# A change to a kernel

A Trainium2 kernel in raw Bass. Each change is traced through the code before it is run; then its result is given, and at the end why.

## The inputs

From the reference program:

~~~python
D_MODEL = 1024
BATCH = 1
SEQ = 512
DEPTH = 1
CHUNK = 64
Q_BLOCK = 128
PLE_DIM = 256
D_MIX = D_MODEL
D_ATTN = D_MIX // 2
D_CONV = D_MIX - D_ATTN
N_HEADS_A = 4
HEAD_DIM_V = D_ATTN // N_HEADS_A
HEAD_DIM_QK = HEAD_DIM_V // 2
CONV_WIDTH = 3
N_IN_PARTS = 8
D_IN = 4 * D_ATTN + 4 * D_CONV
EPS = 1e-6
SUBLN_EPS = 1e-5
DEPTH_2 = 2
N_MIXERS = 2
FOURIER_GROUPS = 4
FOURIER_GROUP_DIM = D_MODEL // FOURIER_GROUPS
RET_HEADS = 4
RET_QK_DIM = D_MODEL // RET_HEADS
RET_V_DIM = 2 * RET_QK_DIM
RET_CHUNK = 128
ROPE_BASE = 10000.0
D_FF = -(-8 * D_MODEL // (3 * 256)) * 256
_drawn_inputs = setup_inputs
def setup_inputs(seed=0):
    out = dict(first_inputs(seed))
    for name, value in second_inputs(seed + 1).items():
        if name != "x":
            out[name + "_2"] = value
    return out
def setup_inputs(seed=0):
    import zlib
    import numpy as np
    out = dict(_drawn_inputs(seed))
    spreads = {}
    factors = {'lambda_k1': 4.164,
     'lambda_q2': 4.39,
     'subln_gain': 6.354,
     'post_norm_gain': 4.275,
     'ple_norm_gain': 7.597,
     'b_ada_2': 5.312,
     'norm_mix_g_2': 44.333,
     'norm_ffn_g_2': 8.0,
     'final_norm_g_2': 8.049,
     'b_ada_final_2': 4.289}
    for name, (base, spread) in spreads.items():
        noise = np.random.default_rng([zlib.crc32(name.encode()), seed]).standard_normal(out[name].shape)
        drawn = base * np.exp(spread * noise) if base else spread * noise
        out[name] = __import__('jax').numpy.asarray(drawn.astype(out[name].dtype))
    for name, factor in factors.items():
        out[name] = (out[name] * factor).astype(out[name].dtype)
    return out
~~~

## The kernel

This version passes the check below. Parts that the changes do not touch are left out, as marked.

~~~python
import concourse.bass as bass
from concourse import mybir
from contextlib import ExitStack
P = 128
S = 512
D = 1024
KD = D // P
NH = 4
FF = 2816
FT = FF // P
NF = S // 2 + 2
HALF = (12, FT - 12)
# ... lines 13 to 28 left out
for _name, _n in (("pre", KD), ("post", KD), ("ple", KD), ("final", KD), ("subln", 1), ("conv", 3 * NH),
# ... lines 30 to 45 left out
for _name, _n in (("body", 8 * NH), ("out", 8), ("ple", 2), ("gate", 8), ("dft1", 1), ("dft2", 2), ("fout", 8),
# ... lines 47 to 53 left out
TI = {}
_c = 0
for _name, _n in (("body", 8 * NH), ("out", 8), ("ple", 8), ("gate", 8), ("dft1", 8), ("dft2", 8), ("fout", 8),
# ... lines 57 to 59 left out
    TI[_name] = _c
    _c += _n
BANK, TURN = [], []
_turns = [0] * 7
for _t in range(_c):
    BANK.append(_t % RING)
for _t in range(TI["out"], TI["up0a"]):
    BANK[_t] = (0, 1, 2, 5, 6, 3, 4)[(_t - TI["out"]) % 7]
for _name, _order in (("fout", (4, 3, 0, 1, 2, 5, 6, 4)), ("down0a", (4, 5, 0, 1, 2, 3, 4, 5)), ("down0b", (4, 5, 0, 1, 2, 3, 4, 5)),
# ... lines 69 to 74 stand in the diff
    TURN.append(_turns[_b])
    _turns[_b] += 1
AUX = {}
_c = 0
for _name, _n in (("pre", 1), ("body", 6 * NH), ("post", 1), ("ple", 1), ("four", 1), ("fshift", 1), ("edge", 1),
                  ("ffn0", 1), ("rnorm", 1),
                  ("ret", NH), ("ffn1", 1), ("final", 1)):
    AUX[_name] = _c
# ... lines 83 to 96 left out
def build(nc, W, ADA, XT, PT, COLS, DIST, ROPE, DECAY, OUT):
# ... lines 98 to 100 left out
    with ctx:
        def sb(name, shape, dt=fp32):
            return ctx.enter_context(nc.sbuf_tensor(name, shape, dt))
        def sem(name):
            return ctx.enter_context(nc.semaphore(name))
        w_raw = sb("w_raw", [P, RING, 1024])
        w_hi = sb("w_hi", [P, RING, 1024], f32r)
# ... lines 108 to 110 left out
        X = sb("X", [P, KD, S])
# ... lines 112 to 116 left out
        sqsum = sb("sqsum", [P, S])
        rinv = sb("rinv", [P, S])
        tmp = sb("tmp", [P, 2, S])
# ... lines 120 to 130 left out
        banks = ctx.enter_context(nc.psum_tensor("banks", [P, 8, 512], fp32))
        aux = banks[:, 7, :]
# ... lines 133 to 135 left out
        zero, eps6, eps5, neglam, gsub = (small[:, n:n + 1] for n in range(5))
# ... lines 137 to 151 left out
        VB, ZA, dist, bias = (area(n) for n in range(2, 6))
# ... lines 153 to 157 left out
        MIX, E = area(0, 8), area(8, 8)
        PV = scr[:, 16 * S:18 * S]
        XH, XL = b_hi, b_lo
# ... lines 161 to 165 left out
        def normed_of(m, part):
            return tmp[:, m % 2, part] if part is FRONT else banks[:, 4 + m % 2, part]
# ... lines 168 to 182 left out
        raw_in = [sem(f"raw_in{s}") for s in range(RING)]
        whi = sem("whi")
        wlo = sem("wlo")
        w_used = sem("w_used")
        ada_in = [sem(f"ada_in{s}") for s in range(ADA_RING)]
        ada_sum, ada_folded = sem("ada_sum"), sem("ada_folded")
        ada_moved, ada_made = sem("ada_moved"), sem("ada_made")
        x_in = [sem(f"x_in{m}") for m in range(KD)]
        first_in, first_hi, rest_in, start_hi = sem("first_in"), sem("first_hi"), sem("rest_in"), sem("start_hi")
        cols_in, p_in, dist_in, rope_in, dec_in = (
            sem(n) for n in ("cols_in", "p_in", "dist_in", "rope_in", "dec_in"))
        const = sem("const")
        link_s = sem("dve_link")
        tile_ready, raw_ready, z_ready = sem("tile_ready"), sem("raw_ready"), sem("z_ready")
        pre_sum = sem("pre_sum")
        bank_read = [sem(f"bank_read{b}") for b in range(7)]
        aux_ready, aux_free = sem("aux_ready"), sem("aux_free")
        sq_ready, sq_added, r_ready = sem("sq_ready"), sem("sq_added"), sem("r_ready")
        res_done = sem("res_done")
        h_ready, h_hi, a_ready = sem("h_ready"), sem("h_hi"), sem("a_ready")
        lam_in, lam_e = sem("lam_in"), sem("lam_e")
        qk_scaled, qk_high = sem("qk_scaled"), sem("qk_high")
        za_t, sc_ready, sc_read, nm_ready, ex_ready, w_ready = (
            sem(n) for n in ("za_t", "sc_ready", "sc_read", "nm_ready", "ex_ready", "w_ready"))
        o_sum_hi, o_sum_lo = sem("o_sum_hi"), sem("o_sum_lo")
        v_hi, wt_hi, pv_ready, o_copied, o_sq, o_r, o_out, mix_hi, mix_ready = (
            sem(n) for n in ("v_hi", "wt_hi", "pv_ready", "o_copied", "o_sq", "o_r", "o_out", "mix_hi",
                             "mix_ready"))
        zc_t, cv_out = sem("zc_t"), sem("cv_out")
        y_sum, y_rest, sum_hi, sum_lo = (sem(n) for n in ("y_sum", "y_rest", "sum_hi", "sum_lo"))
        p_hi, p_ready = sem("p_hi"), sem("p_ready")
        x_new, xg_hi, xg_ready, e_ready = (sem(n) for n in ("x_new", "xg_hi", "xg_ready", "e_ready"))
        gt_s, xh, xl, shift_hi, shift_ready = (
            sem(n) for n in ("gt_s", "xh", "xl", "shift_hi", "shift_ready"))
        z_hi, f_edge, f_low, f_sum, f_hi, f_ready = (
            sem(n) for n in ("z_hi", "f_edge", "f_low", "f_sum", "f_hi", "f_ready"))
        half_ready, half_read, half_sq, half_sum, half_stats, half_ln, half_r = (
            sem(n) for n in ("half_ready", "half_read", "half_sq", "half_sum", "half_stats", "half_ln", "half_r"))
        half_h, half_hi, half_a, half_scaled, half_done, fin = (
            sem(n) for n in ("half_h", "half_hi", "half_a", "half_scaled", "half_done", "fin"))
        hid_t, hid_hi, hid_ready = (sem(n) for n in ("hid_t", "hid_hi", "hid_ready"))
        signs, mid_ready, z_mirrored, z_sum, sine_done = (
            sem(n) for n in ("signs", "mid_ready", "z_mirrored", "z_sum", "sine_done"))
        x_scaled, x_done = sem("x_scaled"), sem("x_done")
# ... lines 227 to 233 stand in the diff
        def query_block(buf, b):
            rows = key_rows(buf).rearrange("p (s q) -> p s q", q=3 * P)
            return rows[:, 0:b + 1, b * P:(b + 1) * P] if b < 3 else rows[:, 1:4, 0:P]
        def key_row(s):
            return slice(7 * P, 8 * P) if s == 3 else slice(S * s, S * s + S - P * s)
        def score_at(b):
            return slice(P, 3 * P) if b == 1 else slice(0, (b + 1) * P)
        NORMS = dict(pre=0, post=1, ple=2, four=3, ffn0=4, rnorm=5, ffn1=6, final=7)
        def col(name, n=0, k=1):
            return cols[:, COL[name] + n:COL[name] + n + k]
        def added(v):
            return (0, 6, 13)[v]
        FRONT, BACK = slice(0, HT), slice(HT, S)
        front_tile = {4: TI["fout"] + 1, 6: TI["retout"], 7: TI["down1b"] + 2}
        def front_of(v, m):
            n = SPLIT[v].index(m)
# ... lines 250 to 255 stand in the diff
            eng.wait_ge(tile_ready, at("tile", t + 1 - TI["out"]))
        def wait_raw(eng, at, t):
            eng.wait_ge(raw_ready, at("tile", t + 1))
        def read_out(ins, t):
            ins.then_inc(bank_read[BANK[t]], 1)
        def wait_read(eng, at, t):
            eng.wait_ge(bank_read[BANK[t]], at("bank", TURN[t] + 1))
        flat = At()
        @block.sync
        def _(sp):
            def load_w(at, c, first=False):
                if not first:
                    sp.wait_ge(wlo, at.pieces(c - RING + 1))
                r = c + min(max(c - CH["dft2"], 0), 2)
# ... lines 270 to 313 left out
            assert pos == [CH["ple"] + 4, 5 * KD]
            until(CH["dft2"])
# ... lines 316 to 322 left out
            for done, count, part, first, last in ((half_done, 2, FRONT, 0, 2), (half_done, 4, FRONT, 2, 4),
# ... lines 324 to 328 left out
                sp.dma_start(OUT[:, first:last, part], X[:, first:last, part]).then_inc(out_done, 16)
            sp.wait_ge(out_done, 9 * 16)
# ... lines 331 to 355 left out
        def _(act):
# ... lines 357 to 364 left out
            def square(at, v, m, src):
                if m >= 3:
                    act.wait_ge(sq_added, added(v) + m - 2)
                dst = sqsum[:, :] if m == 0 else sq[:, m % 2, :]
                act.activation(dst, src, ACT.Square).then_inc(sq_ready, 1)
            def rsqrt(u, n, eps, done, at=flat):
                act.preload_act_table_set("natural_log_exp_and_others")
                act.wait_ge(aux_ready, at("aux", u + 1))
                act.activation(rinv[:, :], aux, ACT.Ln, bias=eps, scale=1.0 / n).then_inc(aux_free, 1)
                act.wait_ge(aux_free, at("aux", u + 1))
                act.activation(rinv[:, :], rinv[:, :], ACT.Exp, scale=-0.5).then_inc(done, 1)
            def vector(g):
                return lambda m: mod[:, KD * g + m:KD * g + m + 1]
            def ada_move(g, at=flat):
# ... lines 379 to 381 left out
                for b in range(4):
                    for q in range(4):
                        ins = act.activation(quads[32 * q:32 * q + 32, :, b], part[32 * b:32 * b + 32, q:32:4], ACT.Copy)
                ins.then_inc(ada_moved, 1)
            def split_squares(v):
                for n, m in enumerate(SPLIT[v]):
                    act.wait_ge(half_read, SPLIT_AT[v] + n + 1)
                    act.activation(front_of(v, m), X[:, m, FRONT], ACT.Square).then_inc(half_sq, 1)
            def back_square(v, t0, m):
                residual_made(act, v, m)
                dst = sq[:, 1, BACK] if (v, m) == (7, KD - 1) else back_of(t0 + m)
                act.activation(dst, X[:, m, BACK], ACT.Square).then_inc(sq_ready, 1)
            def front_rsqrt(v):
                act.wait_ge(half_stats, v - 3)
                act.activation(rinv[:, FRONT], aux[:, FRONT], ACT.Ln, bias=eps6, scale=1.0 / D).then_inc(half_ln, 1)
                act.wait_ge(half_ln, v - 3)
                act.activation(rinv[:, FRONT], rinv[:, FRONT], ACT.Exp, scale=-0.5).then_inc(half_r, 1)
            def back_rsqrt(u):
                act.wait_ge(aux_ready, u + 1)
                act.activation(rinv[:, BACK], aux[:, BACK], ACT.Ln, bias=eps6, scale=1.0 / D).then_inc(aux_free, 1)
                act.wait_ge(aux_free, u + 1)
                act.activation(rinv[:, BACK], rinv[:, BACK], ACT.Exp, scale=-0.5).then_inc(r_ready, 1)
            def split_norm(v, a, u, t0, shift, c):
                def hi(m, part):
                    act.activation(a_hi[:, m, part], normed_of(m, part), ACT.Identity,
                                   bias=shift(m)).then_inc(half_hi if part is FRONT else h_hi, 1)
# ... lines 408 to 436 left out
            act.preload_act_table_set("natural_log_exp_and_others")
# ... lines 438 to 444 left out
            for m in range(KD):
                act.wait_ge(x_in[m], 16)
                act.activation(a_hi[:, m, :], X[:, m, :], ACT.Identity, bias=zero,
                               scale=col("pre", m)).then_inc(h_hi, 1)
# ... lines 449 to 455 left out
                if m >= 3:
                    act.wait_ge(sq_added, m - 2)
                act.activation(banks[:, 4 + m % 2, :] if m else sqsum[:, :], X[:, m, :],
                               ACT.Square).then_inc(sq_ready, 1)
                if m == 5:
                    act.wait_ge(lam_in, 1)
                    act.activation(lamv, lamp, ACT.Exp).then_inc(lam_e, 1)
# ... lines 463 to 465 left out
            act.wait_ge(aux_ready, AUX["pre"] + 1)
            act.activation(RPRE, aux, ACT.Ln, bias=eps6, scale=1.0 / D).then_inc(aux_free, 1)
            act.wait_ge(aux_free, AUX["pre"] + 1)
            act.activation(RPRE, RPRE, ACT.Exp, scale=-0.5).then_inc(r_ready, 1)
            act.activation(ctanh, col("c", 0, KD), ACT.Tanh, scale=0.5).then_inc(lam_e, 1)
            t0, c0 = TI["body"], CH["body"]
            def exps(at, b):
                n = (b + 1) * P
                act.wait_ge(nm_ready, at("unit", b + 1))
                for m in range(2):
                    act.activation(SC[:, b % 2, m, 0:n], SC[:, b % 2, m, 0:n], ACT.Exp, bias=nmx[b % 2][:, m:m + 1],
                                   accum_out=rsum[b % 2][:, m:m + 1]).then_inc(ex_ready, 1)
            def weights_hi(at, b):
                n = (b + 1) * P
                act.wait_ge(aux_ready, at("aux", AUX["body"] + 1 + b + 1))
                src = aux[:, 0:min(n, 3 * P)].rearrange("p (s q) -> p s q", q=P)
                ins = act.activation(query_block(b_hi, b), src, ACT.Copy)
                if b == 3:
                    ins = act.activation(key_rows(b_hi)[:, key_row(3)], aux[:, 3 * P:S], ACT.Copy)
                ins.then_inc(wt_hi, 1)
            with act.Fori(0, NH) as i:
# ... lines 487 to 494 left out
                act.activation(tmp[:, 1, :], banks[:, 3, :], ACT.Tanh, scale=0.5).then_inc(za_t, 1)
                exps(at, 0)
                act.wait_ge(aux_ready, at("aux", AUX["body"] + 1))
# ... lines 498 to 511 left out
                act.activation(tmp[:, 1, :], banks[:, 3, :], ACT.Tanh, scale=0.5).then_inc(zc_t, 1)
                act.wait_ge(pv_ready, at("one", 1))
                act.activation(sq[:, 0, :], banks[:, 4, :], ACT.Copy).then_inc(o_copied, 1)
                act.activation(sqsum[:, :], banks[:, 4, :], ACT.Square).then_inc(o_sq, 1)
                act.wait_ge(o_sq, at("one", 1))
                act.activation(b_hi[:, 8, :], sqsum[:, :], ACT.Copy).then_inc(o_sum_hi, 1)
                act.wait_ge(cv_out, at("one", 1))
                act.activation(b_hi[:, bass.ds(i + 4, 1), :].rearrange("p a s -> p (a s)"), tmp[:, 0, :], ACT.Copy,
                               scale=0.5).then_inc(mix_hi, 1)
                split_w(at, c0 + 11)
                rsqrt(AUX["body"] + 5, P, eps5, o_r, at)
                act.wait_ge(o_out, at("one", 1))
                act.activation(b_hi[:, bass.ds(i, 1), :].rearrange("p a s -> p (a s)"), tmp[:, 0, :],
# ... lines 525 to 527 left out
            for n in range(8):
# ... lines 529 to 535 left out
                if n >= 3:
                    for m in ((0, 1, 2, 3) if n == 3 else (n,)):
                        wait_tile(act, flat, t0 + m)
                        square(flat, 1, m, banks[:, BANK[t0 + m], :])
                        if n == 3 and m == 0:
                            split_w(flat, c0 + n + 4)
            def e_tile(m):
                t = TI["ple"] + m
                wait_tile(act, flat, t)
                read_out(act.activation(E[:, m, :], banks[:, BANK[t], :], ACT.Copy), t)
            def x_high(m):
                act.wait_ge(x_new, m + 1)
# ... lines 548 to 554 stand in the diff
                x_high(m)
                if m < 4:
                    e_tile(m + 4)
                if m == 1:
                    split_w(flat, CH["ple"] + 4)
# ... lines 560 to 566 stand in the diff
                act.activation(b_hi[:, 10, :], sqsum[:, :], ACT.Copy).then_inc(sum_hi, 1)
            def residual_squares(v, t0, ms):
                for m in ms:
                    if m:
                        residual_made(act, v, m)
                    else:
                        wait_read(act, flat, t0)
                    dst = banks[:, BANK[t0 + m], :] if m else sqsum[:, :]
                    act.activation(dst, X[:, m, :], ACT.Square).then_inc(sq_ready, 1)
            def gate_tile(m):
                wait_tile(act, flat, t0 + m)
                bank = banks[:, BANK[t0 + m], :]
                act.activation(bank, bank, ACT.Tanh, scale=0.5).then_inc(gt_s, 1)
            def gate_post(m):
                act.wait_ge(x_new, KD + m + 1)
                dst = banks[:, BANK[t0 + m], :] if m else sqsum[:, :]
                act.activation(dst, X[:, m, :], ACT.Square).then_inc(sq_ready, 1)
                for dst, src in ((XH[:, m, 0:MID], X[:, m, 0:MID]), (XH[:, m, MID:S], X[:, m, S - 1:MID - 1:-1])):
                    ins = act.activation(dst, src, ACT.Identity, bias=zero, scale=gs[:, KD + m:KD + m + 1])
                if m:
                    ins.then_inc(xh, 1)
                else:
                    read_out(ins, t0)
            for n in range(8):
                if n not in (0, 1, 3, 7):
                    split_w(flat, c0 + n + 4)
                if n == 0:
                    sum_high()
                    act.activation(alternating[:, 0:NF - 2:2], ones[0:1, 0:P], ACT.Copy)
                    act.activation(alternating[:, 1:NF - 2:2], ones[0:1, 0:P], ACT.Copy, scale=-1.0)
                    act.activation(alternating[:, NF - 2:NF], ones[0:1, 0:2], ACT.Copy).then_inc(signs, 1)
                if n == 1:
                    act.activation(shift_hl[:, :, 0], mod[:, 0:KD], ACT.Copy, scale=float(S)).then_inc(shift_hi, 1)
                    act.preload_act_table_set("natural_log_exp_and_others")
                    act.wait_ge(aux_ready, AUX["ple"] + 1)
                    act.activation(rinv[:, :], aux, ACT.Ln, bias=eps6, scale=1.0 / D).then_inc(e_ln, 1)
                    act.wait_ge(e_ln, 1)
                    act.activation(aux, rinv[:, :], ACT.Exp, scale=-0.5).then_inc(r_ready, 1)
# ... lines 605 to 614 left out
            act.preload_act_table_set("natural_log_exp_and_others")
            gate_post(KD - 1)
            split_w(flat, c0 + 11)
            act.wait_ge(aux_ready, AUX["four"] + 1)
            act.activation(rcol[:, :], aux[:, 0:TB], ACT.Ln, bias=eps6, scale=1.0 / D).then_inc(aux_free, 1)
            act.wait_ge(aux_free, AUX["four"] + 1)
            act.activation(rcol[:, :], rcol[:, :], ACT.Exp, scale=-0.5).then_inc(r_ready, 1)
            act.wait_ge(r_ready, NORMS["four"] + 1)
            c0, t1 = CH["dft1"], TI["dft1"]
            def mirrored(g):
                wait_tile(act, flat, t1 + 2 * g + 1)
                src, dst = banks[:, BANK[t1 + 2 * g + 1], :], FM[:, g % 2, :]
                act.activation(dst[:, 2 * P:S], src[:, 2 * P:S], ACT.Identity, bias=zero, scale=rcol[:, 3:4])
                if g == 0:
                    act.wait_ge(mid_ready, 1)
                act.activation(dst[:, 0:2 * P], src[:, 0:2 * P], ACT.Identity, bias=zero, scale=r_mid)
                act.activation(half_hi_row[0:1, 2 * P * g:2 * P * g + P + 1], src[0:1, 0:P + 1], ACT.Identity,
                               bias=zero[0:1], scale=rcol[0:1, 2:3]).then_inc(z_mirrored, 1)
            def sums_hi(g):
                act.wait_ge(z_sum, g + 1)
                act.activation(a_hi[:, 2 * g, :], banks[:, BANK[t1 + 2 * g], :], ACT.Copy).then_inc(z_hi, 1)
            mirrored(0)
# ... lines 637 to 642 stand in the diff
            def sine_rows(g):
                t = t0 + 2 * g
                act.wait_ge(sine_done, g + 1)
                src, edge = banks[:, BANK[t], 0:NF], aux[g * P // NH:g * P // NH + 1, 0:NF]
                act.activation(FU[:, 2 * (g % 2), 0:NF], src, ACT.Copy)
                read_out(act.activation(FU[:, 2 * (g % 2) + 1, 0:NF], src, ACT.Identity, scale=flip, bias=zero), t)
                if g == 0:
                    act.wait_ge(aux_ready, AUX["edge"] + 1)
# ... lines 651 to 668 left out
            act.preload_act_table_set("natural_log_exp_and_others")
# ... lines 670 to 676 left out
            def up_body(at, c, t, j, g=None):
                for n in range(2):
# ... lines 679 to 682 left out
                    act.activation(T2[:, n, :], banks[:, BANK[t + 2 * n], :], ACT.Tanh, scale=0.5).then_inc(hid_t, 1)
# ... lines 684 to 689 left out
                    act.activation(dst, HD[:, n, :], ACT.Copy, scale=0.5).then_inc(hid_hi, 1)
            def swiglu(layer, v, t0):
                split_norm(4 + 2 * layer, 1 + 2 * layer, AUX[f"ffn{layer}"], t0, vector(6 * layer + 3),
                           CH[f"up{layer}a"])
                for part, n_hid in zip("ab", HALF):
# ... lines 695 to 720 left out
                    if part == "b":
                        act.preload_act_table_set("natural_log_exp_and_others")
# ... lines 723 to 735 left out
            split_norm(5, 2, AUX["rnorm"], TI["down0b"], vector(6), CH["ret"])
# ... lines 737 to 746 left out
            def head(at, c, t):
                for n in range(3):
                    split_w(at, c + n + 4)
                for n in range(5):
# ... lines 751 to 756 left out
                    if n:
                        act.wait_ge(v_mean, at("four", n))
                        act.activation(b_hi[:, 3 + n, :], VR[:, (n - 1) % 2, :], ACT.Identity,
                                       bias=vmean[:, n - 1:n]).then_inc(vv_hi, 1)
                split_w(at, c + 3 + 4)
                c, t = c + 4, t + 4
                def gate(n, tt):
                    wait_tile(act, at, tt)
                    act.activation(RT[:, n, :], banks[:, BANK[tt], :], ACT.Tanh, scale=0.5).then_inc(gg_t, 1)
                gate(0, t)
                for n in range(4):
                    act.wait_ge(pd, at("four", n + 1))
                    act.activation(b_hi[:, 8 + n, :], tmp[:, n % 2, :], ACT.Copy).then_inc(pd_hi, 1)
                split_w(at, c + 4)
                gate(1, t + 5)
                for n in range(4):
# ... lines 773 to 775 left out
                    act.activation(sqsum[:, :] if n == 0 else sq[:, n % 2, :], Y[:, n, :],
                                   ACT.Square).then_inc(y_sq, 1)
                split_w(at, c + 5)
                act.wait_ge(y_qs, at("three", 3))
                act.activation(b_hi[:, 4, :], sqsum[:, :], ACT.Copy).then_inc(y_sum, 1)
                rsqrt(AUX["ret"], 4 * P, eps6, y_r, at)
                gate(2, t + 10)
                def y_high(n):
                    act.wait_ge(y_f, at("four", n + 1))
                    act.activation(b_hi[:, 8 + n, :], Y[:, n, :], ACT.Copy, scale=0.5).then_inc(y_hi, 1)
# ... lines 786 to 805 left out
            act.preload_act_table_set("natural_log_exp_and_others")
# ... lines 807 to 813 left out
            def finish(m, rooted, part, done):
                act.wait_ge(rooted, m // 2 + 1)
                act.activation(X[:, m, part], X[:, m, part], ACT.Identity, bias=vector(12)(m),
                               scale=gs[:, m:m + 1]).then_inc(done, 1)
# ... lines 818 to 823 left out
            back_rsqrt(AUX["final"])
# ... lines 825 to 827 left out
            act.dma_start(OUT[:, 4, BACK], X[:, 4, BACK]).then_inc(out_done, 16)
        @block.vector
        def _(dve):
            linked = [0]
            def link(ins, at=flat):
                linked[0] += 1
                ins.then_inc(link_s, 1)
                dve.wait_ge(link_s, at("link", linked[0]))
            steps = [0]
            def ada(at=flat, k=1):
                for _ in range(k):
# ... lines 839 to 843 left out
                    if f == 0:
                        ins = dve.tensor_scalar(ada_acc[:, :], src, cact[:, 0:1], None, ALU.mult)
                    else:
                        dve.wait_ge(ada_sum, at("ada", a))
                        ins = dve.scalar_tensor_tensor(out=ada_acc[:, :], in0=src, scalar=cact[:, f:f + 1],
                                                       in1=ada_acc[:, :], op0=ALU.mult, op1=ALU.add)
                    ins.then_inc(ada_sum, 1)
# ... lines 851 to 865 left out
            def add_square(v, m):
                if m < 1:
                    return
                dve.wait_ge(sq_ready, 8 * v + m + 1)
                if m >= 2:
                    dve.wait_ge(sq_added, added(v) + m - 1)
                dve.tensor_tensor(sqsum[:, :], sqsum[:, :], sq[:, m % 2, :], ALU.add).then_inc(sq_added, 1)
# ... lines 873 to 882 left out
            def add_full(v, t0, m):
                dve.wait_ge(sq_ready, 8 * v + m + 1)
                wait_read(dve, flat, t0 + m - 1)
                read_out(dve.tensor_tensor(sqsum[:, :], sqsum[:, :], banks[:, BANK[t0 + m], :], ALU.add), t0 + m)
            def add_front(v, t0, m):
# ... lines 888 to 893 left out
                dve.tensor_tensor(sqsum[:, FRONT], sqsum[:, FRONT], front_of(v, m), ALU.add).then_inc(half_sum, 1)
            def add_back(v, t0, m):
                dve.wait_ge(sq_ready, 8 * v + m + 1)
# ... lines 897 to 906 left out
            def split_norm(name, v, a, shift, t0, g, gain_of):
                low, full = [half_h, half_hi, half_a], [h_ready, h_hi, a_ready]
                def mult(m, part):
# ... lines 910 to 913 left out
                    dve.scalar_tensor_tensor(out=normed_of(m, part), in0=X[:, m, part], scalar=gain_of(m),
                                             in1=rinv[:, part], op0=ALU.mult, op1=ALU.mult).then_inc(up, 1)
# ... lines 916 to 954 left out
                dve.wait_ge(r_ready, NORMS[name] + 1)
# ... lines 956 to 968 left out
            def residual(at, t, m, g, kept=False):
                wait_tile(dve, at, t)
                ins = dve.scalar_tensor_tensor(out=X[:, m, :], in0=banks[:, BANK[t], :],
                                               scalar=mod[:, KD * g + m:KD * g + m + 1], in1=X[:, m, :],
                                               op0=ALU.mult, op1=ALU.add)
                if kept:
                    ins.then_inc(res_done, 1)
# ... lines 976 to 986 left out
            dve.tensor_scalar(ones_r[:, :], tmp[:, 0, 0:P], 1.0, None, ALU.mult).then_inc(const, 1)
# ... lines 988 to 996 left out
            def add_raw_square(m, done):
                dve.wait_ge(sq_ready, m + 1)
                if m >= 2:
                    dve.wait_ge(sq_added, m - 1)
                dve.tensor_tensor(sqsum[:, :], sqsum[:, :], banks[:, 4 + m % 2, :], ALU.add).then_inc(done, 1)
            dve.wait_ge(first_in, 16)
            dve.tensor_copy(w_hi[:, 0, 0:HT * 2], w_raw[:, 0, 0:HT * 2]).then_inc(start_hi, 1)
            for m in range(KD):
                raw_low(m)
                if 0 < m < KD - 1:
                    add_raw_square(m, sq_added)
                if m == 3:
# ... lines 1009 to 1011 left out
                    link(dve.tensor_tensor(lt[:, 0:2, :], lc[:, 0:2, :], lc[:, 2:4, :], ALU.mult))
# ... lines 1013 to 1015 left out
            link(dve.tensor_tensor(neglam, lamv[:, 1:2], lamv[:, 0:1], ALU.subtract))
            link(dve.tensor_scalar(neglam, neglam, -LAM_INIT, None, ALU.add))
            link(dve.tensor_scalar(gsub, col("subln"), 0.5 * (1.0 - LAM_INIT), None, ALU.mult))
            link(dve.tensor_scalar(gple, col("ple", 0, KD), 0.5, None, ALU.mult))
            link(dve.memset(G[:, 0:2], 0.0))
            dve.wait_ge(r_ready, 1)
            link(dve.tensor_tensor(RPRE2, RPRE, RPRE, ALU.mult))
            dve.wait_ge(lam_e, 2)
            link(dve.tensor_scalar(ctanh, ctanh, 1.0, 0.5, ALU.add, ALU.mult))
            link(dve.tensor_tensor(cact, ctanh, col("c", 0, KD), ALU.mult))
            dve.wait_ge(dist_in, 16)
            t0 = TI["body"]
            A0 = AUX["body"]
            def softmax_a(at, b):
# ... lines 1030 to 1032 left out
                for m in range(2):
                    dve.tensor_tensor_reduce(out=SC[:, b % 2, m, 0:n], in0=banks[:, 5 + m, score_at(b)],
                                             in1=bias[:, 3 * P - P * b:S], scale=0.125, scalar=-3.0e38, op0=ALU.add,
# ... lines 1036 to 1038 left out
            def softmax_b(at, b):
                n = (b + 1) * P
                dve.wait_ge(ex_ready, at("eight", 2 * b + 2))
                link(dve.reciprocal(rrec, rsum[b % 2]), at)
                link(dve.tensor_scalar(c1[:, 0:1], rrec[:, 1:2], neglam, None, ALU.mult), at)
                if b >= 2:
                    dve.wait_ge(aux_ready, at("aux", A0 + 1 + b - 2 + 1))
                link(dve.tensor_scalar(WT[:, b % 2, 0:n], SC[:, b % 2, 0, 0:n], rrec[:, 0:1], None, ALU.mult), at)
                dve.scalar_tensor_tensor(out=WT[:, b % 2, 0:n], in0=SC[:, b % 2, 1, 0:n], scalar=c1[:, 0:1],
                                         in1=WT[:, b % 2, 0:n], op0=ALU.mult, op1=ALU.add).then_inc(w_ready, 1)
            def weights_lo(at, b):
# ... lines 1050 to 1052 left out
                ins = dve.tensor_tensor(query_block(b_lo, b), src, query_block(b_hi, b).bitcast(fp32), ALU.subtract)
                if b == 3:
                    last = key_row(3)
                    ins = dve.tensor_tensor(key_rows(b_lo)[:, last], aux[:, 3 * P:S],
                                            key_rows(b_hi)[:, last].bitcast(fp32), ALU.subtract)
                ins.then_inc(aux_free, 1)
# ... lines 1059 to 1068 left out
            with dve.Fori(0, NH) as i:
                at = At(i, chunk=8, tile=8, bank=2, aux=6, unit=4, one=1, two=2, eight=8, link=per_link,
# ... lines 1071 to 1075 left out
                link(dve.tensor_scalar(bias, dist, cols[:, bass.ds(i + COL["slope"], 1)], 8.0, ALU.mult, ALU.mult), at)
# ... lines 1077 to 1086 left out
                read_out(dve.scalar_tensor_tensor(out=ZA, in0=tmp[:, 1, :], scalar=1.0, in1=banks[:, 3, :],
# ... lines 1088 to 1090 left out
                dve.tensor_tensor(b_lo[:, 8, :], aux, b_hi[:, 8, :].bitcast(fp32), ALU.subtract).then_inc(aux_free, 1)
# ... lines 1092 to 1107 left out
                link(dve.tensor_scalar(tmp[:, 0, :], G[:, 0:S], tap[0], None, ALU.mult), at)
                for j in (1, 2):
                    link(dve.scalar_tensor_tensor(out=tmp[:, 0, :], in0=G[:, j:j + S], scalar=tap[j],
                                                  in1=tmp[:, 0, :], op0=ALU.mult, op1=ALU.add), at)
# ... lines 1112 to 1114 left out
                link(dve.tensor_tensor(tmp[:, 0, :], tmp[:, 0, :], VB, ALU.mult), at)
# ... lines 1116 to 1121 left out
                read_out(dve.scalar_tensor_tensor(out=sq[:, 1, :], in0=tmp[:, 1, :], scalar=1.0, in1=banks[:, 3, :],
                                                  op0=ALU.add, op1=ALU.mult), t0 + 7)
                wait_read(dve, at, t0 + 7)
                dve.tensor_tensor(tmp[:, 0, :], tmp[:, 0, :], sq[:, 1, :], ALU.mult).then_inc(cv_out, 1)
# ... lines 1126 to 1128 left out
                dve.scalar_tensor_tensor(out=b_lo[:, bass.ds(i + 4, 1), :].rearrange("p a s -> p (a s)"),
                                         in0=tmp[:, 0, :], scalar=0.5,
# ... lines 1131 to 1133 left out
                dve.tensor_tensor(b_lo[:, 8, :], sqsum[:, :], b_hi[:, 8, :].bitcast(fp32),
# ... lines 1135 to 1139 left out
                link(dve.tensor_tensor(tmp[:, 0, :], sq[:, 0, :], rinv[:, :], ALU.mult), at)
                dve.scalar_tensor_tensor(out=tmp[:, 0, :], in0=tmp[:, 0, :], scalar=gsub, in1=ZA,
# ... lines 1142 to 1144 left out
                dve.tensor_tensor(b_lo[:, bass.ds(i, 1), :].rearrange("p a s -> p (a s)"), tmp[:, 0, :],
# ... lines 1146 to 1153 left out
            for n in range(8):
                if n >= 3:
                    for m in ((0, 1, 2, 3) if n == 3 else (n,)):
                        dve.wait_ge(sq_ready, 8 + m + 1)
                        read_out(dve.tensor_copy(MIX[:, m, :], banks[:, BANK[t0 + m], :]), t0 + m)
                        add_square(1, m)
# ... lines 1160 to 1165 left out
                                      b_hi[:, 8:10, :].rearrange("p k s -> p (k s)").bitcast(fp32),
                                      ALU.subtract).then_inc(p_ready, 1)
            t1 = TI["ple"]
            def xg_lo(m):
                dve.wait_ge(xg_hi, m + 1)
                dve.tensor_tensor(a_lo[:, m, :], X[:, m, :], a_hi[:, m, :].bitcast(fp32),
                                  ALU.subtract).then_inc(xg_ready, 1)
# ... lines 1173 to 1186 stand in the diff
            t0 = TI["gate"]
            dve.wait_ge(r_ready, 3)
            dve.wait_ge(ada_made, NH + 1)
            scale_columns(1, col("mix", 0, KD), 1)
            for m in range(4, KD):
                wait_read(dve, flat, t1 + m)
            for m in range(KD):
                ins = dve.scalar_tensor_tensor(out=E[:, m, :], in0=E[:, m, :], scalar=gple[:, m:m + 1], in1=aux,
                                               op0=ALU.mult, op1=ALU.mult)
                ins.then_inc(*((e_ready, 1) if m < KD - 1 else (aux_free, 1)))
# ... lines 1197 to 1200 left out
            def xg_low(m):
                if m:
                    dve.wait_ge(xh, m)
                else:
                    wait_read(dve, flat, t0)
                for n, src in enumerate((X[:, m, 0:MID], X[:, m, S - 1:MID - 1:-1])):
                    part = slice(MID, S) if n else slice(0, MID)
                    ins = dve.scalar_tensor_tensor(out=XL[:, m, part], in0=src, scalar=gs[:, KD + m:KD + m + 1],
                                                   in1=XH[:, m, part].bitcast(fp32), op0=ALU.mult, op1=ALU.subtract)
                ins.then_inc(xl, 1)
            def add_gate_square(m):
                dve.wait_ge(sq_ready, 8 * 3 + m + 1)
# ... lines 1213 to 1215 left out
                if m < KD - 1:
                    read_out(dve.tensor_tensor(sqsum[:, :], sqsum[:, :], bank, ALU.add), t0 + m)
                else:
                    dve.tensor_tensor(rinv[:, 0:MID], sqsum[:, 0:MID], bank[:, 0:MID], ALU.add)
                    read_out(dve.tensor_tensor(rinv[:, MID:S], sqsum[:, S - 1:MID - 1:-1], bank[:, S - 1:MID - 1:-1],
                                               ALU.add), t0 + m)
            for m in range(KD):
                bank = banks[:, BANK[t0 + m], :]
                dve.wait_ge(gt_s, m + 1)
                dve.wait_ge(*((e_ready, m + 1) if m < KD - 1 else (aux_free, AUX["ple"] + 1)))
                link(dve.scalar_tensor_tensor(out=bank, in0=bank, scalar=1.0, in1=E[:, m, :], op0=ALU.add, op1=ALU.mult))
# ... lines 1227 to 1236 stand in the diff
            def token_pairs(g):
                dve.wait_ge(z_mirrored, g + 1)
                low, high = banks[:, BANK[td + 2 * g], :], banks[:, BANK[td + 2 * g + 1], :]
                for h in range(2):
                    for first, last, op in ((0, P + 1, ALU.add), (P + 1, 2 * P, ALU.subtract)):
                        part = slice(2 * P * h + first, 2 * P * h + last)
                        ins = dve.scalar_tensor_tensor(out=low[:, part], in0=low[:, part], scalar=rcol[:, h:h + 1],
                                                       in1=FM[:, g % 2, part], op0=ALU.mult, op1=op)
                ins.then_inc(z_sum, 1)
# ... lines 1246 to 1258 left out
            dve.wait_ge(aux_ready, AUX["fshift"] + 1)
            first, edge = (aux[:, 2 * NH * n:2 * NH * (n + 1)].rearrange("p (g n) -> p g n", n=2) for n in range(2))
            link(dve.tensor_reduce(corr[:, 0:NH], first, AX.X, ALU.add))
            link(dve.tensor_copy(corr[:, NH:2 * NH], corr[:, 0:NH]))
            dve.tensor_reduce(corr[0:1, NH:2 * NH], edge[0:1], AX.X, ALU.add).then_inc(aux_free, 1)
            dve.wait_ge(aux_free, AUX["fshift"] + 1)
            t0 = TI["dft2"]
# ... lines 1266 to 1270 left out
            for g in range(NH):
                tz, tc = t0 + 2 * g, t0 + 2 * g + 1
                zs, flipped, cs = FU[:, 2 * (g % 2), :], FU[:, 2 * (g % 2) + 1, :], banks[:, BANK[tc], :]
                A, B = FM[:, 2 * (g % 2), :], FM[:, 2 * (g % 2) + 1, :]
# ... lines 1275 to 1281 left out
                ins = dve.scalar_tensor_tensor(out=A[:, mirrored], in0=zs[:, back], scalar=but0, in1=cs[:, back],
                                               op0=ALU.mult, op1=ALU.add)
                if g == NH - 1:
                    ins.then_inc(aux_free, 1)
# ... lines 1286 to 1322 left out
            def swiglu(layer, v, a_in, with_ada, t_in, g_in):
                g0 = 6 * layer
                split_norm(f"ffn{layer}", v - 1, a_in, vector(g0 + 3), t_in, g_in, gain(2 + 2 * layer))
                for part, n_hid in zip("ab", HALF):
# ... lines 1327 to 1340 left out
                    elif with_ada:
                        n_pairs = n_hid // 4
                        began = steps[0]
                        with dve.Fori(0, n_pairs) as i:
                            at = At(i, tile=8, bank=2, hid=4, ada=8, adaslot=64, vector=1, eight=8, link=2)
# ... lines 1346 to 1389 left out
            def rotate(at, t):
# ... lines 1391 to 1394 left out
                for n in range(2):
# ... lines 1396 to 1403 left out
                    link(dve.tensor_tensor(RT[:, 1, :], x2, SIN, ALU.mult), at)
# ... lines 1405 to 1410 left out
                    link(dve.tensor_tensor(RT[:, 3, :], x2, COS, ALU.mult), at)
# ... lines 1412 to 1414 left out
            def gate(at, n, tt):
                dve.wait_ge(gg_t, at("four", n + 1))
                read_out(dve.scalar_tensor_tensor(out=GG[:, n, :], in0=RT[:, n, :], scalar=1.0,
                                                  in1=banks[:, BANK[tt], :], op0=ALU.add, op1=ALU.mult), tt)
            def head(at, t):
# ... lines 1420 to 1448 left out
                def add_sq(n):
# ... lines 1450 to 1452 left out
                    dve.tensor_tensor(sqsum[:, :], sqsum[:, :], sq[:, n % 2, :], ALU.add).then_inc(y_qs, 1)
# ... lines 1454 to 1460 left out
                dve.tensor_tensor(b_lo[:, 4, :], sqsum[:, :], b_hi[:, 4, :].bitcast(fp32), ALU.subtract).then_inc(y_rest, 1)
                def product(n, tt):
                    wait_read(dve, at, tt)
                    wait_read(dve, at, t + 6 + n)
                    link(dve.tensor_tensor(GG[:, n, :], GG[:, n, :], Y[:, n, :], ALU.mult), at)
                def normed(n):
                    dve.tensor_tensor(Y[:, n, :], GG[:, n, :], rinv[:, :], ALU.mult).then_inc(y_f, 1)
# ... lines 1468 to 1529 left out
            dve.wait_ge(r_ready, 8)
# ... lines 1531 to 1536 left out
        def _(pe):
# ... lines 1538 to 1573 left out
            def split_tiles(v, t0, ks, rhs, ready):
                kept = {}
                pe.wait_ge(aux_free, AUX[("ffn0", "rnorm", "ffn1", "final")[v - 4]])
# ... lines 1577 to 1601 left out
            def back_stats(v, t0):
# ... lines 1603 to 1605 left out
                if v == 7:
                    pe.wait_ge(sq_ready, 8 * v + KD)
                    mm = pe.matmul(aux[:, BACK], ones, sq[:, 1, BACK], start=False, stop=True)
                mm.then_inc(aux_ready, 1)
# ... lines 1610 to 1701 left out
            def stats(at, u):
                if u > 0:
                    pe.wait_ge(aux_free, at("aux", u))
                pe.matmul(aux, ones, sqsum[:, :], start=True, stop=True).then_inc(aux_ready, 1)
            def split_stats(at, u, slot):
                pe.wait_ge(aux_free, at("aux", u))
                pe.matmul(aux, ones_r[:, :], b_lo[:, slot, :], start=True, stop=False)
                pe.matmul(aux, ones_r[:, :], b_hi[:, slot, :], start=False, stop=True).then_inc(aux_ready, 1)
# ... lines 1710 to 1712 left out
            A0, t0 = AUX["body"], TI["body"]
# ... lines 1714 to 1726 left out
            def transpose_v(at):
                wait_read(pe, at, t0 + 2)
                pe.wait_ge(aux_free, at("aux", A0))
                for s in range(TB):
                    mm = pe.transpose(aux[:, s * P:(s + 1) * P], VB[:, s * P:(s + 1) * P], ident)
                mm.then_inc(aux_ready, 1)
            def transpose_w(at, b):
                pe.wait_ge(w_ready, at("unit", b + 1))
                pe.wait_ge(aux_free, at("aux", A0 + 1 + b))
                for s in range(b + 1):
                    mm = pe.transpose(aux[:, s * P:(s + 1) * P], WT[:, b % 2, s * P:(s + 1) * P], ident)
                mm.then_inc(aux_ready, 1)
            def values(at):
                pe.wait_ge(aux_free, at("aux", A0 + 2 + TB - 1))
# ... lines 1741 to 1770 left out
            def first_hook(n):
                if n == 20:
                    pe.wait_ge(pre_sum, 1)
                    stats(flat, AUX["pre"])
# ... lines 1775 to 1788 left out
            def out_hook(n):
                body_tail(last, n)
                if n == 31:
                    pe.wait_ge(aux_free, AUX["body"] + 6 * NH)
            gemm(flat, TI["out"], KD, ATT_KS, rhs_b, mix_wait, hook=out_hook)
            pe.wait_ge(p_ready, 1)
            def gemm_e(t0):
                for m in range(KD):
# ... lines 1797 to 1799 left out
                    if m == 2:
                        pe.wait_ge(sq_added, added(1) + 7)
                        stats(flat, AUX["post"])
            gemm_e(TI["ple"])
            def gate_wait(k):
                pe.wait_ge(xg_ready, k + 1)
            def gate_hook(n):
                if n == 32:
                    pe.wait_ge(sum_lo, 1)
                    split_stats(flat, AUX["ple"], 10)
            gemm(flat, TI["gate"], KD, range(KD), rhs_a, gate_wait, True, gate_hook)
            t0, c0 = TI["dft1"], CH["dft1"]
            slot = c0 % RING
            def rinv_columns():
                wait_read(pe, flat, TI["gate"] + KD - 1)
                pe.wait_ge(aux_free, AUX["four"])
                for tt in range(TB):
                    mm = pe.matmul(aux[:, tt:tt + 1], rinv[:, tt * P:(tt + 1) * P], ones[:, 0:1], start=True, stop=True)
                mm.then_inc(aux_ready, 1)
            def shift_columns():
                pe.wait_ge(shift_ready, 1)
                pe.wait_ge(aux_free, AUX["fshift"])
                for n in range(2):
                    out = aux[:, 2 * NH * n:2 * NH * (n + 1)]
                    for k in range(2):
                        f = slice(k * S + n * P, k * S + (n + 1) * P)
                        sh = shift_hl[:, k:KD:2, :]
                        pe.matmul(out, w_lo[:, slot, f], sh, start=(k == 0), stop=False)
                        mm = pe.matmul(out, w_hi[:, slot, f], sh, start=False, stop=(k == 1))
                return mm
            for g in range(NH):
                pe.wait_ge(xl, 2 * g + 2)
                for tt in range(TB):
                    t = t0 + 2 * g + tt // 2
                    if tt % 2 == 0:
                        wait_bank(flat, t)
                    for k in range(2):
                        begins = g == 0 and tt == 0 and k == 0
                        if begins:
                            pe.wait_ge(wlo, flat.pieces(c0 + 1))
                        xh_t, xl_t = (a[:, 2 * g + k, tt * P:(tt + 1) * P] for a in (XH, XL))
                        wh, wl = (w[:, slot, k * S:k * S + 2 * P] for w in (w_hi, w_lo))
                        out = banks[:, BANK[t], (tt % 2) * 2 * P:(tt % 2 + 1) * 2 * P]
                        mm = pe.matmul(out, xh_t, wl, start=(k == 0), stop=False)
                        if begins:
                            mm.then_inc(w_used, 1)
                        pe.matmul(out, xl_t, wh, start=False, stop=False)
# ... lines 1847 to 1856 stand in the diff
            def table(h, cos):
                c = c0 + cos
                if (c, h) not in begun:
                    begun.add((c, h))
                    pe.wait_ge(wlo, flat.pieces(c) + QUARTERS // 2 * (h + 1))
                w = slice(h * S, h * S + NF)
                return w_hi[:, c % RING, w], w_lo[:, c % RING, w]
# ... lines 1864 to 1893 left out
            def edge_sums():
                pe.wait_ge(aux_free, AUX["edge"])
# ... lines 1896 to 1905 left out
                middle_token(out, slice(P, P + step * (P // NH * (NH - 1)) + 1, step)).then_inc(aux_ready, 1)
# ... lines 1907 to 1947 left out
            def token_major(at, t0):
                for k in range(KD):
                    for tt in range(TB):
                        if k == 0:
                            wait_bank(at, t0 + tt)
                        if tt == 0:
                            begins, wh, wl = chunk_begins(at, S)
                        c = slice(tt * P, (tt + 1) * P)
                        out = banks[:, BANK[t0 + tt], :]
                        mm = pe.matmul(out, a_hi[:, k, c], wl, start=(k == 0), stop=False)
                        if begins and tt == 0:
# ... lines 1959 to 1963 left out
            def group_stats(at):
                pe.wait_ge(y_rest, at("one", 1))
                split_stats(at, AUX["ret"], 4)
# ... lines 1967 to 2058 left out
def tables():
# ... lines 2060 to 2062 left out
    scale = (S * 256) ** -0.5
# ... lines 2064 to 2113 left out
~~~

## The check

Each version is built for the chip and then run in the instruction-level simulator with its race detector on. The run must end, and the outputs must be finite and agree with the reference within bounds. A version can fail by a data race, a semaphore race, a deadlock, NaN or inf, wrong values, a read of memory that it has not written, or a refusal by the build. The simulator fills memory that was never written with NaN and refuses most reads of bytes that still belong to an earlier tile.

## Change 1, to the kernel above

~~~diff
--- before.py
+++ after.py
@@ -69,6 +69,7 @@
                       ("down1a", (4, 5, 0, 1, 2, 3, 4, 5)), ("down1b", (4, 5, 0, 1, 2, 3, 4, 5))):
     for _m, _b in enumerate(_order):
         BANK[TI[_name] + _m] = _b
+BANK[TI["dft1"] + 7], BANK[TI["dft2"]] = BANK[TI["dft1"] + 1], BANK[TI["dft1"]]
 for _t in range(TI["ret"], TI["up1a"]):
     BANK[_t] = (_t - TI["ret"]) % 7
 for _b in BANK:
@@ -227,7 +228,7 @@
         rot, rot_hi, rot_ready, v_mean, vv_hi, v_ready, gg_t, pd, pd_hi, y_sq, y_qs, y_r, y_f, y_hi, y_ready = (
             sem(n) for n in ("rot", "rot_hi", "rot_ready", "v_mean", "vv_hi", "v_ready", "gg_t", "pd", "pd_hi",
                              "y_sq", "y_qs", "y_r", "y_f", "y_hi", "y_ready"))
-        out_done, e_ln = sem("out_done"), sem("e_ln")
+        out_done, e_ln, post_ln = sem("out_done"), sem("e_ln"), sem("post_ln")
         block = ctx.enter_context(nc.Block())
         def key_rows(buf):
             return buf[:, 9:12, :].rearrange("p k s -> p (k s)")
@@ -250,6 +251,8 @@
             return banks[:, BANK[front_tile[v] + n] if v in front_tile else 6, FRONT]
         def back_of(t):
             return banks[:, BANK[t], BACK]
+        def embedding_square(m):
+            return banks[:, BANK[TI["ple"] + 6 + m % 2], :] if m else sqsum[:, :]
         def residual_made(eng, v, m):
             eng.wait_ge(res_done, (KD - 1) * (v - 4) + m)
         def wait_tile(eng, at, t):
@@ -548,7 +551,11 @@
                 act.activation(a_hi[:, m, :], X[:, m, :], ACT.Copy).then_inc(xg_hi, 1)
             e_tile(0)
             e_tile(1)
-            rsqrt(AUX["post"], D, eps6, r_ready)
+            act.preload_act_table_set("natural_log_exp_and_others")
+            act.wait_ge(aux_ready, AUX["post"] + 1)
+            act.activation(rinv[:, :], aux, ACT.Ln, bias=eps6, scale=1.0 / D).then_inc(post_ln, 1)
+            act.wait_ge(post_ln, 1)
+            act.activation(aux, rinv[:, :], ACT.Exp, scale=-0.5).then_inc(r_ready, 1)
             e_tile(2)
             e_tile(3)
             for m in range(KD):
@@ -560,7 +567,9 @@
                 if 4 <= m < 7:
                     split_w(flat, CH["ple"] + m + 1)
             for m in range(KD):
-                square(flat, 2, m, E[:, m, :])
+                if m >= 3:
+                    act.wait_ge(sq_added, added(2) + m - 2)
+                act.activation(embedding_square(m), E[:, m, :], ACT.Square).then_inc(sq_ready, 1)
             c0, t0 = CH["gate"], TI["gate"]
             def sum_high():
                 act.wait_ge(sq_added, added(2) + 7)
@@ -637,6 +646,7 @@
             for g in range(1, NH):
                 mirrored(g)
                 sums_hi(g - 1)
+            act.wait_ge(aux_ready, AUX["fshift"] + 1)
             split_w(flat, c0 + 4, free=True)
             sums_hi(NH - 1)
             c0, t0 = CH["dft2"], TI["dft2"]
@@ -1173,14 +1183,22 @@
             dve.wait_ge(r_ready, 2)
             for m in range(KD):
                 wait_read(dve, flat, t0 + m)
-                link(dve.tensor_tensor(tmp[:, m % 2, :], MIX[:, m, :], rinv[:, :], ALU.mult))
+                ins = dve.tensor_tensor(tmp[:, m % 2, :], MIX[:, m, :], aux, ALU.mult)
+                if m < KD - 1:
+                    link(ins)
+                else:
+                    ins.then_inc(aux_free, 1)
+                    dve.wait_ge(aux_free, AUX["post"] + 1)
                 dve.scalar_tensor_tensor(out=X[:, m, :], in0=tmp[:, m % 2, :], scalar=col("post", m), in1=X[:, m, :],
                                          op0=ALU.mult, op1=ALU.add).then_inc(x_new, 1)
                 if m:
                     xg_lo(m - 1)
             xg_lo(KD - 1)
-            for m in range(KD):
-                add_square(2, m)
+            for m in range(1, KD):
+                dve.wait_ge(sq_ready, 8 * 2 + m + 1)
+                if m >= 2:
+                    dve.wait_ge(sq_added, added(2) + m - 1)
+                dve.tensor_tensor(sqsum[:, :], sqsum[:, :], embedding_square(m), ALU.add).then_inc(sq_added, 1)
             dve.wait_ge(sum_hi, 1)
             dve.tensor_tensor(b_lo[:, 10, :], sqsum[:, :], b_hi[:, 10, :].bitcast(fp32),
                               ALU.subtract).then_inc(sum_lo, 1)
@@ -1227,10 +1245,12 @@
                 dve.tensor_tensor(X[:, m, :], X[:, m, :], bank, ALU.add).then_inc(x_new, 1)
                 if m > 1:
                     add_gate_square(m - 1)
-                if m:
+                if 0 < m < 5:
                     xg_low(m - 1)
+            xg_low(4)
             add_gate_square(KD - 1)
-            xg_low(KD - 1)
+            for m in range(5, KD):
+                xg_low(m)
             td = TI["dft1"]
             dve.wait_ge(r_ready, NORMS["four"] + 1)
             dve.tensor_tensor(r_mid, rcol[:, 2:3], but0, ALU.mult).then_inc(mid_ready, 1)
@@ -1847,10 +1867,9 @@
                         mm = pe.matmul(out, xh_t, wh, start=False, stop=(k == 1))
                     if tt % 2:
                         mm.then_inc(tile_ready, 1)
-                    if g == 3 and tt == 1:
-                        shift_columns().then_inc(aux_ready, 1)
-                if g == 1:
-                    rinv_columns()
+                    if g == 2 and tt == 1:
+                        rinv_columns()
+            shift_columns().then_inc(aux_ready, 1)
             td, t1 = t0, TI["dft2"]
             c0 = CH["dft2"]
             begun = set()
~~~

### Trace

1. Hunks in order.
- `BANK[TI["dft1"] + 7]` and `BANK[TI["dft2"]]` are reassigned, before the `TURN` loop.
- A semaphore `post_ln` is added.
- `embedding_square(m)` is added: the bank of tile ple+6 or ple+7, or `sqsum` for m = 0.
- ACT's post rsqrt becomes Ln into `rinv` (`post_ln`), then Exp into `aux`; `aux_free` no longer rises there.
- ACT's embedding squares go to PSUM instead of `sq`.
- ACT gains `wait_ge(aux_ready, AUX["fshift"] + 1)` before `split_w(flat, c0 + 4, free=True)`.
- DVE multiplies MIX by `aux`; the m = 7 multiply raises `aux_free`. Its square adds read `embedding_square(m)`.
- DVE's `xg_low` calls for m = 4..7 move later.
- PE moves `rinv_columns` into g = 2 after tt = 1, and `shift_columns` after the g loop.

2. Banks. The row `(0, 1, 2, 5, 6, 3, 4)` is indexed by `(_t - TI["out"]) % 7`, with eight tiles each for out, ple, gate, dft1 and dft2.
- ple starts at offset 8: 1,2,5,6,3,4,0,1.
- gate, offset 16: 2,5,6,3,4,0,1,2.
- dft1, offset 24: 5,6,3,4,0,1,2,5.
- dft2, offset 32: 6,3,4,0,1,2,5,6.

After the swap dft1 is 5,6,3,4,0,1,2,6 and dft2 is 5,3,4,0,1,2,5,6. Banks 5 and 6 each still get three turns in this stretch, so later turns are unchanged. `TURN` is computed afterwards, so waits and increments through `BANK`/`TURN` agree.

3. Does aux stay safe during the post norm? PE's `stats(flat, AUX["post"])` raises `aux_ready`. ACT waits for it, runs Ln into `rinv`, waits `post_ln` 1 (an explicit completion wait for the same-engine read of `rinv`), then writes `aux` with `r_ready`. DVE waits `r_ready` 2 before reading `aux`. PE's next aux write is `split_stats(flat, AUX["ple"], 10)`, which waits `aux_free` at `AUX["ple"]` = `AUX["post"] + 1`. That increment now comes from DVE's m = 7 multiply, the last aux reader. DVE completes in order, so PE cannot overwrite aux early.

4. The same increment replaces a link for m = 7: `dve.wait_ge(aux_free, AUX["post"] + 1)` guards the read of `tmp[:, 1, :]`. Can another increment meet it? PE's post stats already waited for `aux_free` at `AUX["post"]`, and the following increment belongs to the ple phase on DVE itself. Only this instruction can supply the value. `linked[0]` drops by one for both sides, as increments and waits use the same counter. Operands are legal: one PSUM input to VectorE, and an fp32 ScalarE write to PSUM.

5. Embedding squares: m = 0 to `sqsum`, odd m to bank 1 (ple+7), even m to bank 0 (ple+6). `sqsum` was last read by PE's post stats, and ACT has waited for their `aux_ready`. ACT reads ple+6 and ple+7 in `e_tile(6)` and `e_tile(7)`, both before the squares on the same FIFO queue and after `wait_tile`, so PE has finished those tiles.
- m = 1 writes bank 1, m = 2 bank 0, neither needing an add.
- m = 3 writes bank 1 after `sq_added` 13 + 1, the add of m = 1.
- m = 7 writes bank 1 after 13 + 5, the add of m = 5.

DVE adds m after `sq_ready` 16 + m + 1, and meanwhile ACT can only be in the other bank. Seven adds take `sq_added` from 13 to 20, which `sum_high` expects (`added(2) + 7`).

6. Can PE enter banks 0 or 1 during those squares? The Trainium skill's PSUM page states that two engines in one bank and quadrant at once raise a collision. `e_tile(6)` already released bank 0, so `wait_bank` alone would let gate+5 in; gate+6 likewise takes bank 1. The closing line is in `gate_hook`: `if n == 32: pe.wait_ge(sum_lo, 1)`. With eight k steps a tile, n = 32 is the start of tile 4, in bank 4; tiles 0 to 3 use 2, 5, 6, 3. The body of `gemm` is left out; gate has eight 1024-wide chunks for eight tiles over eight k, so n = 32 starts tile 4 if tiles 0 to 3 run before it. `sum_lo` follows `sum_hi`, which follows the last add, so gate+5 and gate+6 come after every square and its reader.

7. Does waiting for `sum_lo` close a cycle? It needs ACT's squares, which need E (ple tiles, already done) and `x_high`, which needs `x_new` from DVE's post loop. None of these needs gate tile 4.

8. `rinv` now holds the logarithm, read only by ACT's own Exp under `post_ln`. The ple Ln overwrites it after `aux_ready` at `AUX["ple"] + 1`, which is behind the whole post loop. The printed DVE post reader was moved to `aux`.

9. Moved `xg_low`: at loop m = 1..4 it runs 0..3, then 4, `add_gate_square(7)`, then 5, 6, 7. Eight `xl` increments remain in order. Waits are `xh` ≥ m, raised by `gate_post`, and no printed part of `gate_post` waits for `xl`. Nothing overwrites X, `gs` or XH between.

10. `rinv_columns` in g = 2: PE has waited `xl` 6, from `xg_low(5)`, which DVE issues after `add_gate_square(7)`; `wait_read` of gate+7 also covers the `rinv` writes. `aux_free` at `AUX["four"]` comes from DVE's E loop. ACT's `split_w(flat, c0 + 11)` before the rcol Ln can only need PE to have begun dft1, which takes `xl` 2 inside the DVE loop. Nothing circular appears.

11. Tile dft1+7 in bank 6 now needs dft1+1 released during g = 3, tt = 2. The releasing line is in omitted DVE lines. It can depend on `mirrored(0)`, or at latest `sums_hi(0)`, which ACT runs after `mirrored(1)`. These need rcol (from `rinv_columns`, already issued in g = 2) and tiles dft1+1 and dft1+3, all earlier. PE therefore gets bank 6. The dft2 tile 0 in bank 5 needs dft1+0, released on the same footing; dft2+6 needs `sine_rows(0)`'s `read_out`.

12. `shift_columns` now follows all dft1 matmuls and still reads `w_hi` and `w_lo` at `slot`. Formerly `mirrored(3)` waiting for dft1+7 implied those reads were done before the unguarded `split_w(..., free=True)`; now it would not. The new `act.wait_ge(aux_ready, AUX["fshift"] + 1)` restores that, and the increment sits on the last shift matmul, with matmuls completing in program order per the skill's TensorE page. PE's condition there is `shift_ready`, whose increment is not printed, and ACT's rcol Ln release, which is before the wait in ACT's order. Its two accumulation groups run one after the other in the aux bank, so `start` on the second clears nothing still open.

13. Aux sequence stays four, fshift, edge: `edge_sums` waits `aux_free` at `AUX["edge"]`, raised by DVE after its fshift reads. The one extra semaphore is a small growth.

14. Weighing: no fault was found. The riskiest new access is ACT's square into banks 0 and 1 after their release to gate+5 and gate+6; `pe.wait_ge(sum_lo, 1)` at n = 32 closes it, given that the unprinted `gemm` runs tiles 0 to 3 before tile 4. The second risk is the unprinted release of dft1+1. The forecast is that the version passes.

Verdict before the run: it passes the check (chance of passing: 83 in 100).

### Result

The version passed the check.

## Why change 1 passed

A near version failed with a data race:

~~~text
RaceCondition: Single-core race (core 0)
WRITE(w_hi) without proper synchronization with prior op READ(w_hi) which is PE instruction #1524, but this WRITE is only synchronized with PE instructions through #1522.
Prior Instruction I-5836 :  PE Matmult out=[dt.float32@banks_set+3584:[[4096, 128], [1, 8]]] in=[dt.float32r@shift_hl_set:[[16, 128], [4, 4], [1, 2]], dt.float32r@w_hi_set+2048:[[4096, 128], [1, 128]]] start_tensor_calc=False stop_tensor_calc=False tile_size=(128, 128) tile_position=(0, 0) 
[cut]
~~~

From that version to this one:

~~~diff
--- before.py
+++ after.py
@@ -647,4 +647,5 @@
                 mirrored(g)
                 sums_hi(g - 1)
+            act.wait_ge(aux_ready, AUX["fshift"] + 1)
             split_w(flat, c0 + 4, free=True)
             sums_hi(NH - 1)
~~~

The place most likely to break is the weight slot that `shift_columns` reads. The change moves that call from `g == 3 and tt == 1` to after the whole dft1 loop, so the `tile_ready` of tile dft1+7, which `mirrored(3)` waits for, no longer covers its reads. ACT's `split_w(flat, c0 + 4, free=True)` then refills the slot. In the message `w_hi` has a partition step of 4096, so the ring has four slots of 1024 and chunk c0+4 lands on the slot of c0.

The near version lacked only `act.wait_ge(aux_ready, AUX["fshift"] + 1)`. There the write of `w_hi` was ordered through PE #1522, likely the last dft1 matmul, while #1524 still read it. That matmul has `shift_hl` as an input and writes 8 columns at `banks` offset 3584 = 7 × 512, which is `aux`: the `w_hi` matmul of n = 0, k = 0. The writer's name is cut; `split_w` is likely.

The added wait is met by the increment on the last shift matmul, and the skill's TensorE page says matmuls complete in program order, so every shift read precedes the refill. The rule, from the message, is that a write must be ordered after each earlier read of its bytes.

On a chip. No chip run of this version is shown, and a pass in the simulator leaves that open.

The trace in hindsight. The forecast was right. Step 12 decided it: it saw that `mirrored(3)` formerly covered the shift reads, that the move broke this, and that the new wait restores it; the near run shows exactly that race. Step 1 is wrong on one small point: `xg_low(7)` does not move later, since it was the last of these calls before the change and still is. Step 6 rested on the unprinted body of `gemm`, step 10 on the unprinted body of `split_w`, step 11 on an unprinted release of dft1+1, and step 12 on an unprinted increment of `shift_ready`. The pass settles for the simulator that no deadlock follows from these and that the squares in banks 0 and 1 meet no data race.

To carry over. When matmuls are moved past the tile signal that a later refill of their weight slot relied on, find the refill's remaining waits and check that one of them shows the last moved matmul complete, as an increment on it or on a later matmul does.
